# A change to a kernel

A Trainium2 kernel in Tile. Each change is traced through the code before it is run; then its result is given, and at the end why.

## The inputs

From the reference program:

~~~python
D_MODEL = 2048
BATCH = 1
SEQ = 512
DEPTH = 1
DEC_BATCH = 8
DEC_SEQ = 1
PAST_LEN = 4096
PAGE_SIZE = 128
MIX_WIDTH = D_MODEL
DN_WIDTH = MIX_WIDTH // 2
DN_HEADS = 8
DN_HEAD_DIM = DN_WIDTH // DN_HEADS
CONV_W = 4
CHUNK = 64
POOL_WIDTH = MIX_WIDTH - DN_WIDTH
POOL_WINDOWS = (2, 4, 8, 16)
N_POOL_GROUPS = len(POOL_WINDOWS)
POOL_GROUP = POOL_WIDTH // N_POOL_GROUPS
POOL_BUF = max(POOL_WINDOWS) - 1
D_FF = -(-8 * D_MODEL // (3 * 256)) * 256
IN_COLS = 4 * DN_WIDTH + 2 * DN_HEADS + POOL_WIDTH
EPS = 1e-6
kernel_name = "hymba_gdn_pool_decoder_step"
_drawn_inputs = setup_inputs
def setup_inputs(seed: int = 0) -> dict:
    key = jax.random.key(seed)
    ks = jax.random.split(key, 20)
    f32 = jnp.float32
    def nrm(k, shape, scale):
        return jax.random.normal(k, shape, f32) * scale
    x_prompt = nrm(ks[0], (BATCH, SEQ, D_MODEL), 1.0)
    x_sample = nrm(ks[1], (DEC_BATCH, DEC_SEQ, D_MODEL), 1.0)
    state_delta = nrm(ks[2], (DEPTH, DEC_BATCH, DN_HEADS, DN_HEAD_DIM, DN_HEAD_DIM), DN_HEAD_DIM ** -0.5)
    state_conv = nrm(ks[3], (DEPTH, DEC_BATCH, CONV_W - 1, 3 * DN_WIDTH), 1.0)
    state_pool = nrm(ks[4], (DEPTH, DEC_BATCH, POOL_BUF, POOL_WIDTH), 1.0)
    norm_mix = 1.0 + nrm(ks[5], (DEPTH, D_MODEL), 0.02)
    w_in = nrm(ks[6], (DEPTH, D_MODEL, IN_COLS), D_MODEL ** -0.5)
    conv_w = nrm(ks[7], (DEPTH, CONV_W, 3 * DN_WIDTH), CONV_W ** -0.5)
    a_log = jnp.log(jax.random.uniform(ks[8], (DEPTH, DN_HEADS), f32, 1.0, 16.0))
    dt = jnp.exp(jax.random.uniform(ks[9], (DEPTH, DN_HEADS), f32, math.log(1e-3), math.log(1e-1)))
    dt_bias = dt + jnp.log(-jnp.expm1(-dt))
    dn_norm = 1.0 + nrm(ks[10], (DEPTH, DN_HEAD_DIM), 0.02)
    w_pool = nrm(ks[11], (DEPTH, N_POOL_GROUPS, POOL_GROUP, POOL_GROUP), POOL_GROUP ** -0.5)
    pool_scale = 1.0 + nrm(ks[12], (DEPTH, POOL_WIDTH), 0.1)
    w_out = nrm(ks[13], (DEPTH, MIX_WIDTH, D_MODEL), (2 * DEPTH * MIX_WIDTH) ** -0.5)
    norm_ffn = 1.0 + nrm(ks[14], (DEPTH, D_MODEL), 0.02)
    w_gate_up = nrm(ks[15], (DEPTH, D_MODEL, 2 * D_FF), D_MODEL ** -0.5)
    w_down = nrm(ks[16], (DEPTH, D_FF, D_MODEL), (2 * DEPTH * D_FF) ** -0.5)
    norm_final = 1.0 + nrm(ks[17], (D_MODEL,), 0.02)
    return {"x_prompt": x_prompt, "x_sample": x_sample,
            "state_delta": state_delta, "state_conv": state_conv, "state_pool": state_pool,
            "norm_mix": norm_mix, "w_in": w_in, "conv_w": conv_w, "a_log": a_log,
            "dt_bias": dt_bias, "dn_norm": dn_norm, "w_pool": w_pool, "pool_scale": pool_scale,
            "w_out": w_out, "norm_ffn": norm_ffn, "w_gate_up": w_gate_up, "w_down": w_down,
            "norm_final": norm_final}
def setup_inputs(seed=0):
    import zlib
    import numpy as np
    out = dict(_drawn_inputs(seed))
    spreads = {}
    factors = {'dn_norm': 8.0, 'norm_ffn': 5.457, 'norm_final': 2.816}
    for name, (base, spread) in spreads.items():
        noise = np.random.default_rng([zlib.crc32(name.encode()), seed]).standard_normal(out[name].shape)
        drawn = base * np.exp(spread * noise) if base else spread * noise
        out[name] = __import__('jax').numpy.asarray(drawn.astype(out[name].dtype))
    for name, factor in factors.items():
        out[name] = (out[name] * factor).astype(out[name].dtype)
    return out
~~~

## The kernel

This version passes the check below. Parts that the changes do not touch are left out, as marked.

~~~python
from contextlib import ExitStack
import concourse.bass as bass
import concourse.tile as tile
from concourse import mybir
from concourse._compat import with_exitstack
from concourse.masks import make_identity
F32 = mybir.dt.float32
F32R = mybir.dt.float32r
I32 = mybir.dt.int32
AF = mybir.ActivationFunctionType
ALU = mybir.AluOpType
AX = mybir.AxisListType
PSUM = bass.MemoryType.PSUM
DRAM = bass.MemoryType.DRAM
P = 128
D = 2048
KT = D // P
NB = 8
SEQ = 512
NTOK = NB + SEQ
# ... lines 21 to 23 left out
FT = FF // P
EPS = 1e-6
POOLBUF = 15
CHUNKS = ((0, 264), (264, 520))
HALF = NTOK // 2
FP = FT // 2
SIZES = (7, 7, 8)
HG = 8
# ... lines 32 to 37 left out
class Weave:
# ... lines 39 to 42 left out
    def step(self):
# ... lines 44 to 56 left out
def decoder_kernel(ctx, tc, x_prompt, x_sample, state_delta, state_conv, state_pool, norm_mix, w_in,
# ... lines 58 to 63 left out
    dram = ctx.enter_context(tc.tile_pool(name="dram", bufs=1, space=DRAM))
    ps_mm = ctx.enter_context(tc.tile_pool(name="ps_mm", bufs=3, space=PSUM))
    ps_dn = ctx.enter_context(tc.tile_pool(name="ps_dn", bufs=5, space=PSUM))
    wpl = ctx.enter_context(tc.tile_pool(name="wpl", bufs=3))
# ... lines 68 to 71 left out
    c1 = c1s.enter_context(tc.tile_pool(name="c1", bufs=1, side="right"))
    def pst():
        return ps_dn.tile([P, 512], F32, tag="dn", name="dn")
# ... lines 75 to 105 left out
    mix = [mixa[:, k, :] for k in range(8)] + [mixb[:, k, :] for k in range(8)]
# ... lines 107 to 109 left out
    h_d = dram.tile([KT, P, NTOK], F32, name="h_d")
    a_d = dram.tile([FP, P, 8, HALF], F32, name="a_d")
    weave = Weave()
    def granule(view, k0, n, mcols, parts=None):
        raw = wpl.tile([P, HG * P], F32, tag="raw", name="raw")
        hi = wpl.tile([P, HG * P], F32R, tag="hi", name="hi")
        lo = wpl.tile([P, HG * P], F32R, tag="lo", name="lo")
        f = n * mcols
        def load():
            sp.dma_start(raw[:, :f].rearrange("p (k c) -> p k c", k=n), view[:, k0:k0 + n, :])
        def cut(eng, r=slice(0, f)):
            if eng is act:
                act.copy(hi[:, r], raw[:, r])
            else:
                dve.tensor_tensor(lo[:, r], raw[:, r], hi[:, r].bitcast(F32), op=ALU.subtract)
# ... lines 125 to 133 left out
    def weights(view, K, parts=None):
# ... lines 135 to 137 left out
        k0 = 0
        for n in sizes:
            hi, lo = granule(view, k0, n, P, parts)
# ... lines 141 to 144 left out
    def accumulators():
        return [ps_mm.tile([P, c1 - c0], F32, tag="mm", name="mm") for c0, c1 in CHUNKS]
    def step(acc, w, hi, lo, ci, k):
        c0, c1 = CHUNKS[ci]
# ... lines 149 to 152 left out
    def product(w, hi, lo, evict, skew=SKEW):
# ... lines 154 to 171 left out
        dve.tensor_tensor(lo, src, hi.bitcast(F32), op=ALU.subtract)
    def part(hk, half, k0=0, k1=8):
        return (mixa, mixb)[hk][:, k0:k1, HALF * half:HALF * half + HALF]
    def subtract(dst, a, b, eng=dve):
# ... lines 176 to 223 left out
    with tc.tile_pool(name="ph0", bufs=2) as ph0, tc.high_priority(offset=10 * AHEAD), tc.manual_schedule():
# ... lines 225 to 257 left out
        class Block:
# ... lines 259 to 264 left out
            def turn(self):
                self.pt = pt = pst()
                for kk in range(2):
                    for t in range(2):
                        c = 256 * kk + P * t
                        te.transpose(pt[:, c:c + P], xts[1 + 2 * self.ci + t][:, (self.k + kk) * P:(self.k + kk + 1) * P],
                                     ident)
            def fetch(self):
                act.copy(self.raw, self.pt.rearrange("p (k c) -> p k c", k=2))
# ... lines 274 to 291 left out
        hi3, lo3 = (ph0.tile([P, HG * P], F32R, name=f"{x}3", bufs=1) for x in ("hi", "lo"))
# ... lines 293 to 319 left out
        def first(ci, j):
# ... lines 321 to 324 left out
                acc_second[ci] = ps_mm.tile([P, CHUNKS[ci][1] - CHUNKS[ci][0]], F32, tag="mm", name="mm")
# ... lines 326 to 441 left out
    with ExitStack() as p1:
# ... lines 443 to 445 left out
        def d1tile(tag, shape, name, dtype=F32):
# ... lines 447 to 638 left out
        def decay(h):
# ... lines 640 to 642 left out
            for c in range(NCH):
                dve.scalar_tensor_tensor(dm[:, ck(c)], gcb[:, ck(c)], gcs[:, c, h:h + 1], mneg,
                                         op0=ALU.subtract, op1=ALU.min)
# ... lines 646 to 651 left out
        def keys(h):
            kT, nn = mixb[:, h % 4, 0:SEQ], mixb[:, 4 + h % 4, 0:SEQ]
            kd = kds[h] = d1tile("kd", [P, SEQ], "kd")
            _, dm = decay(h)
# ... lines 656 to 677 left out
            for q in range(4):
                r = slice(32 * q, 32 * q + 32)
                sp.dma_start(nd_d[h, q].rearrange("c s j -> s c j"), nn3[r, :, r])
            for q in range(4):
                r = slice(32 * q, 32 * q + 32)
                pool.memset(nn3[r, :, r], 0.0)
        def eliminate(b):
            hs = slice(4 * b, 4 * b + 4)
# ... lines 686 to 691 left out
            for t in range(31, 0, -1):
# ... lines 693 to 697 left out
                dve.tensor_tensor(u[:, 0:t, t:32], u[:, 0:t, t:32], tv, op=ALU.subtract)
# ... lines 699 to 703 left out
        def delta(h, qT, vT):
# ... lines 705 to 716 left out
            act.copy(xt_, xp)
# ... lines 718 to 752 left out
            S = None
            for c in range(NCH):
# ... lines 755 to 767 left out
                act.copy(W, wp[:, 0:P])
# ... lines 769 to 771 left out
                S2 = d1tile("S", [P, P], "S")
                if S is None:
                    dve.tensor_copy(S2, dp[:, 0:P])
                else:
                    dve.scalar_tensor_tensor(S2, S, egl[:, c, h:h + 1], dp[:, 0:P], op0=ALU.mult, op1=ALU.add)
                    te.matmul(op_[:, ck(c)], qts[:, ck(c)], S, start=True, stop=False)
                te.matmul(op_[:, ck(c)], aq[:, ck(c)], W, start=(S is None), stop=True)
                S = S2
# ... lines 780 to 792 left out
        def gate(h, on):
# ... lines 794 to 797 left out
            dve.scalar_tensor_tensor(mix[h][:, NB:NTOK], otp, dnw, mix[h][:, NB:NTOK], op0=ALU.mult, op1=ALU.mult)
# ... lines 799 to 836 left out
        def sample_out():
# ... lines 838 to 847 left out
            dve.tensor_tensor(us, vv, ks, op=ALU.subtract)
# ... lines 849 to 869 left out
        def conv_out():
            for half in range(2):
                pt = pst()
                te.transpose(pt[:96, 0:P], ccs[:, 4 * half:4 * half + 4, :].rearrange("p b t -> p (b t)"), ident)
                st = d1tile("st", [P, P], "st")
                dve.tensor_copy(st[:96, :], pt[:96, 0:P])
                for b in range(4):
                    act.dma_start(nc_sample[0, 4 * half + b, 2, :].rearrange("(t p) -> t p", p=P),
                                 st[24 * b:24 * b + 24, :])
# ... lines 879 to 881 left out
            st = d1tile("st", [P, P], "st")
            dve.tensor_copy(st[:72, :], pt[:72, 0:P])
            sp.dma_start(nc_prompt[0, 0].rearrange("j (t p) -> (j t) p", p=P), st[:72, :])
        def z_tile(h):
            w = weights(win_view(3072 + h * P), KT)
            def evict(ci, c0, c1, acc):
                act.activation(mix[h][:, c0:c1], acc, AF.Silu)
            product(w, xhk, xlk, evict)
        wpv = w_pool[0].rearrange("g (k p) c -> p g k c", p=P)
        def pool_tile(t, operands):
# ... lines 892 to 896 left out
            def evict(ci, c0, c1, acc):
                if ci == 0:
                    act.copy(pe0[:, 15:15 + 256], acc[:, NB:264])
                    act.copy(pcs[:, :, t], acc[:, 0:NB])
                else:
                    act.copy(pe0[:, 15 + 256:15 + 512], acc)
# ... lines 903 to 906 left out
            while d < win:
                lo = 15 - (win - 2 * d)
                nxt = d1tile("g3", [P, 528], "pes")
                dve.tensor_tensor(nxt[:, lo:527], cur[:, lo:527], cur[:, lo - d:527 - d], op=ALU.add)
# ... lines 911 to 913 left out
            pw = d1tile("s2", [P, NTOK], "pw")
            dve.scalar_tensor_tensor(pw[:, NB:NTOK], cur[:, 15:527], 1.0 / win, pe0[:, 15:527],
                                     op0=ALU.mult, op1=ALU.subtract)
            dve.tensor_tensor(pw[:, 0:NB], spv[:, :, t], pcs[:, :, t], op=ALU.add)
            dve.scalar_tensor_tensor(pw[:, 0:NB], pw[:, 0:NB], 1.0 / win, pcs[:, :, t],
                                     op0=ALU.mult, op1=ALU.subtract)
            hi, lo = operands(t)
            split(hi, lo, pw)
        def pool_mix(gi, dh, dl):
            hi, lo = granule(wpv[:, gi], 0, 2, 256)
            yield 1
            for mo in range(2):
                w = [(hi[:, k, mo * P:(mo + 1) * P], lo[:, k, mo * P:(mo + 1) * P]) for k in range(2)]
                m = 8 + 2 * gi + mo
                for ci, (c0, c1) in enumerate(CHUNKS):
                    acc = {ci: pst()[:, :c1 - c0]}
                    for k in range(2):
                        step(acc, w, dh, dl, ci, k)
                    with tc.high_priority(offset=AHEAD):
                        act.activation(mix[m][:, c0:c1], acc[ci], AF.Copy, scale=pscale(m - 8))
                    yield 1
        def pool_out():
            pt = pst()
            te.transpose(pt[:64, 0:P], pcs.rearrange("p b t -> p (b t)"), ident)
            st = d1tile("st", [P, P], "st")
            dve.tensor_copy(st[:64, :], pt[:64, 0:P])
            for b in range(NB):
                act.dma_start(np_sample[0, b, 14, :].rearrange("(t p) -> t p", p=P), st[8 * b:8 * b + 8, :])
# ... lines 942 to 944 left out
            st = d1tile("st", [P, P], "st")
            dve.tensor_copy(st[:120, :], pt[:120, 0:P])
            sp.dma_start(np_prompt[0, 0].rearrange("j (t p) -> (j t) p", p=P), st[:120, :])
        def qv_tiles(h):
            utf = utfs[h % 2].rearrange("p a c j -> p (a c) j")
            for q in range(4):
                r = slice(32 * q, 32 * q + 32)
# ... lines 952 to 958 left out
        for b in range(2):
            for h in range(4 * b, 4 * b + 4):
                qkv_tile(1, h, mixb[:, h % 4, 0:SEQ],
                         {0: ext_first, 1: ext_second}.get(h))
# ... lines 963 to 977 left out
        def operands(t):
            gi = t // 2
            if gi not in splits:
                tags = ("ext", "ext") if gi == 3 else (("aq", "vs"), ("qts", "xt_"))[gi % 2]
                dh = [d1tile(x, [P, NTOK], "dh", F32R) for x in tags]
                dl = [d1tile("kd", [P, NTOK], "dl", F32R) for _ in range(2)]
# ... lines 984 to 990 left out
        order = [*range(8), 14, 15, 12, 13, 10, 11, 8, 9]
        subtract(part(0, 1), part(0, 1), part(0, 0))
        for k in order[:14]:
            split(xhk[k], xlk[k], mix[k])
        w = weights(w_out[0].rearrange("(k p) c -> p k c", p=P)[:, :, 8 * P:9 * P], KT)
        acc_out = [ps_mm.tile([P, HALF], F32, tag="mm", name="mm") for _ in range(3)]
        def step_out(i, half):
            k = order[i]
            (wh, wl), c = w[k], slice(HALF * half, HALF * half + HALF)
# ... lines 1000 to 1004 left out
        for i in range(KT + SKEW):
            if i == 14:
                weave.finish(1)
                for k in order[14:]:
                    split(xhk[k], xlk[k], mix[k])
# ... lines 1010 to 1013 left out
            weave.step()
        mixed(2, 8)
        mixed(0, 2)
    pres.close()
    c1s.close()
    def stacked(name, bufs=1, side="left"):
        stack = ExitStack()
        return stack, stack.enter_context(tc.tile_pool(name=name, bufs=bufs, side=side, reuse_waits="tile"))
    f12s, f12 = stacked("f12", side="right")
    def form_tiles(pool_, name):
        return tuple(pool_.tile([P, 8, HALF], F32R, name=name + x) for x in "hl")
    b11, b21 = form_tiles(f12, "b11"), form_tiles(f12, "b21")
    t4s, t4p = stacked("t4p", side="right")
    sc0s, sc0 = stacked("sc0", side="right")
    p2as, p2a = stacked("p2a", side="right")
    sqa = p2a.tile([P, NTOK], F32, name="sqa")
    rb2 = p2a.tile([P, NTOK], F32, name="rb2")
    p2s, p2 = stacked("p2", side="right")
    cm = p2.tile([P, 3, HALF], F32, name="cmo")
    wov = w_out[0].rearrange("(k p) c -> p k c", p=P)
    forms = {"B11": (xh[:, 0:8, 0:HALF], xl[:, 0:8, 0:HALF]), "B21": (xh[:, 8:16, 0:HALF], xl[:, 8:16, 0:HALF]),
             "B22": (xh[:, 8:16, HALF:], xl[:, 8:16, HALF:]), "T1": (xh[:, 0:8, HALF:], xl[:, 0:8, HALF:]),
             "T2": b11, "T3": b21, "T4": form_tiles(t4p, "t4o")}
    wgv = w_gate_up[0].rearrange("(k p) c -> p k c", p=P)
    FORM = {"M1": ("A11", "B11"), "M2": ("A12", "B21"), "M3": ("S4", "B22"), "M4": ("A22", "T4"),
            "M5": ("S1", "T1"), "M6": ("S2", "T2"), "M7": ("S3", "T3")}
    FIRST = ("M1", "M2", "M4", "M7", "M6", "M5", "M3")
    LASTLY = ("M1", "M7", "M6", "M5", "M3", "M2", "M4")
    STEADY = ("M1", "M4", "M7", "M6", "M5", "M2", "M3")
    fb = mixb.rearrange("p k c -> p (k c)")
    quarters = mixa[:, 0:4, :].rearrange("p k c -> p (k c)").rearrange("p (q c) -> p q c", q=8)
    rows = [mix[m] for m in (4, 5, 10, 11, 12, 13, 14, 15)]
    def load_raw(src, t=None):
        if t is None:
            t = wpl.tile([P, HG * P], F32, tag="raw", name="raw")
        t = t[:, :src.shape[1] * P]
        sp.dma_start(t.rearrange("p (k c) -> p k c", c=P), src)
        return t
    def cut_raw(raw, pool_=wpl):
        n = raw.shape[1]
        hi = pool_.tile([P, HG * P], F32R, tag="hi", name="hi")[:, :n]
        lo = pool_.tile([P, HG * P], F32R, tag="lo", name="lo")[:, :n]
        act.copy(hi, raw)
        dve.tensor_tensor(lo, raw, hi.bitcast(F32), op=ALU.subtract)
        return [x.rearrange("p (k c) -> p k c", c=P) for x in (hi, lo)]
    def passes(acc, w, form, start=True, stop=True, ks=None):
        (wh, wl), (xf, xg) = w, forms[form]
        for k in ks or range(wh.shape[1]):
            te.matmul(acc, wh[:, k, :], xf[:, k, :], start=start and k == 0, stop=False)
            te.matmul(acc, wh[:, k, :], xg[:, k, :], start=False, stop=False)
            te.matmul(acc, wl[:, k, :], xf[:, k, :], start=False, stop=stop and k == wh.shape[1] - 1)
    class Pair:
        def __init__(self, view, out):
            self.view, self.out, self.raw, self.w, self.bank, self.between = view, out, {}, {}, {}, {}
        def load(self, name, t=None):
            self.raw[name] = load_raw(self.view(int(name[1]) - 1, int(name[2]) - 1), t)
        def cut(self, name, pool_=wpl):
            self.w[name] = cut_raw(self.raw[name], pool_)
        def add(self, name):
            r = self.raw
            a, b, dst, op = {"S3": ("A11", "A21", "A21", ALU.subtract), "S2": ("A22", "S3", "A22", ALU.subtract),
                             "S1": ("S2", "A11", "A11", ALU.add), "S4": ("A12", "S2", "A12", ALU.subtract)}[name]
            r[name] = r[dst]
            dve.tensor_tensor(r[name], r[a], r[b], op=op)
        def multiply(self, n):
            self.bank[n] = self.take()
            w, form = FORM[n]
            k0 = 0
            for k, task in self.between.get(n, ()):
                if k > k0:
                    passes(self.bank[n], self.w[w], form, stop=False, ks=range(k0, k))
                task()
                k0 = k
            passes(self.bank[n], self.w[w], form, ks=range(k0, self.w[w][0].shape[1]))
        def take(self):
            return pst()[:, :HALF]
        def combine(self, n):
            m1, u2, u3 = (cm[:, q, :] for q in range(3))
            b = self.bank
            if n == "M1":
                act.copy(m1, b[n])
            elif n == "M6":
                dve.tensor_tensor(u2, m1, b[n], op=ALU.add)
                dve.tensor_tensor(u3, u2, b["M7"], op=ALU.add)
                self.out(1, 0, u3, b["M4"])
            elif n == "M5":
                self.out(1, 1, u3, b[n])
                dve.tensor_tensor(u2, u2, b[n], op=ALU.add)
            elif n == "M2":
                self.out(0, 0, m1, b[n])
            elif n == "M3":
# ... lines 1105 to 1132 stand in the diff
            self.to, self.done = to, done
        def take(self):
            return ps_mm.tile([P, HALF], F32, tag="mm", name="mm")
        def add(self, name):
            r = self.raw
            a, b, dst, op = {"S3": ("A11", "A21", "A21", ALU.subtract), "S2": ("A22", "S3", "S3", ALU.subtract),
                             "S1": ("S2", "A11", "A11", ALU.add), "S4": ("A12", "S2", "S2", ALU.subtract)}[name]
            r[name] = r[dst]
            dve.tensor_tensor(r[name], r[a], r[b], op=op)
        def combine(self, n):
            m1, u2, u3 = (cm[:, q, :] for q in range(3))
            p = self.bank[n]
            def add(x, a, b=None):
                dve.tensor_tensor(x, a, x if b is None else b, op=ALU.add)
            if n == "M1":
                act.copy(m1, p)
                add(self.to(0, 0), m1)
            elif n == "M7":
                add(u3, p, m1)
            elif n == "M6":
                add(u3, p)
                add(u2, p, m1)
                add(self.to(1, 1), u3)
                add(self.to(1, 0), u3)
            elif n == "M5":
                add(self.to(1, 1), p)
                self.done(1, 1)
                add(u2, p)
                add(self.to(0, 1), u2)
            elif n == "M3":
                add(self.to(0, 1), p)
                self.done(0, 1)
            elif n == "M2":
                add(self.to(0, 0), p)
                self.done(0, 0)
# ... lines 1168 to 1174 stand in the diff
        for i, (q, n) in enumerate(steps):
            j = i % 7
            hook(q, j)
            if q + 1 < len(pairs):
# ... lines 1179 to 1198 stand in the diff
        act.activation(sg[:, i, c], sg[:, i, c], AF.Silu)
    def up_out(i, half, a, b):
        dve.tensor_tensor(quarters[:, 4 + 2 * i + half, :], a, b, op=ALU.add)
    def ffn_pair(fp, up):
        return Pair(lambda i, j: wgv[:, 8 * j:8 * j + 8, up * FF + (2 * fp + i) * P:up * FF + (2 * fp + i + 1) * P],
                    up_out if up else gate_out)
    gu = [ffn_pair(fp, up) for fp in range(FP) for up in range(2)]
    def gated(fp):
        dve.tensor_tensor(quarters[:, 0:4, :], quarters[:, 4:8, :],
                          sg.rearrange("p i (h c) -> p (i h) c", h=2), op=ALU.mult)
    def to_dram(fp):
        q = quarters
        pool.tensor_tensor(q[:, 4:8:2, :], q[:, 1:4:2, :], q[:, 0:2, :], op=ALU.subtract)
        pool.tensor_tensor(q[:, 5, :], q[:, 3, :], q[:, 4, :], op=ALU.subtract)
        pool.tensor_tensor(q[:, 7, :], q[:, 2, :], q[:, 5, :], op=ALU.subtract)
        pool.dma_start(a_d[fp], q)
    def sample_state(i):
        h, hf = divmod(i, 2)
        bs = slice(4 * hf, 4 * hf + 4)
# ... lines 1218 to 1232 left out
    def roots(half):
        pn = pst()
        for j, t0 in enumerate((0, P, HALF - P)):
            te.matmul(pn[:, 2 * j:2 * j + 2], sqa[:, HALF * half + t0:HALF * half + t0 + P], ones[:, 0:2],
# ... lines 1237 to 1243 left out
    def diagonals(rv):
        dg = p2a.tile([P, HALF], F32, tag="dg", name="dg", bufs=1)
        for j, (t0, n) in enumerate(((0, P), (P, P), (2 * P, HALF - 2 * P))):
            dve.tensor_scalar(dg[:, t0:t0 + n], ident[:, P - n:P], rv[:, j:j + 1], None, op0=ALU.mult)
        return dg
    def spread(half, dg):
        pb = pst()[:, :HALF]
        te.matmul(pb, ones, dg, start=True, stop=True)
        act.copy(rb2[:, HALF * half:HALF * half + HALF], pb)
# ... lines 1253 to 1256 left out
    def normed(hk, half, k0, k1, eng=dve):
        x, rb = part(hk, half, k0, k1), rb2[:, HALF * half:HALF * half + HALF]
        eng.tensor_tensor(x, x, rb.rearrange("p (o c) -> p o c", o=1).broadcast_to([P, k1 - k0, HALF]), op=ALU.mult)
    def mix_t1(k0, k1, eng=dve):
        x = part(0, 0, k0, k1)
        eng.tensor_tensor(x, part(0, 1, k0, k1), x, op=ALU.subtract)
    def cut_form(name, src, k0=0, k1=8):
        hi, lo = forms[name]
        cuts = [slice(k, k + 2) for k in range(k0, k1, 2)]
        for r in cuts:
            act.copy(hi[:, r, :], src[:, r, :])
        for r in cuts:
            dve.tensor_tensor(lo[:, r, :], src[:, r, :], hi[:, r, :].bitcast(F32), op=ALU.subtract)
    clock, ready, weigh = [0], [], []
    def out_pair(m0):
        def out(i, half, a, b):
            x = mix[m0 + i][:, HALF * half:HALF * half + HALF]
            dve.tensor_tensor(x, x, a, op=ALU.add)
            dve.tensor_tensor(x, x, b, op=ALU.add)
            if half:
                ready.append((m0 + i, clock[0]))
        return Pair(lambda i, j: wov[:, 8 * j:8 * j + 8, (m0 + i) * P:(m0 + i + 1) * P], out)
    def squares_out(now=False):
        while ready and (now or ready[0][1] + 1 < clock[0]):
            m, _ = ready.pop(0)
            sq = p2.tile([P, NTOK], F32, tag="sq", name="sq")
            act.activation(sq, mix[m], AF.Square)
            pool.dma_start(h_d[m], mix[m])
            (dve if now else pool).tensor_tensor(sqa, sqa, sq, op=ALU.add)
            weigh.append((m, clock[0] + 3))
        while weigh and (now or weigh[0][1] <= clock[0]):
            m, _ = weigh.pop(0)
            act.activation(mix[m], mix[m], AF.Copy, scale=nffn(m))
    PAIRS = (10, 12, 0, 2, 4, 6)
    ops = [out_pair(m) for m in PAIRS]
    last = out_pair(KT - 2)
    r21o = fb[:, 6 * NTOK:6 * NTOK + HG * P]
    xr = p2.tile([P, NTOK], F32, name="xr")
    sp.dma_start(xr, xs_d[8])
    raw9 = [load_raw(wov[:, 8 * k:8 * k + 8, 9 * P:10 * P]) for k in range(2)]
    ops[0].load("A11")
    w9 = [cut_raw(raw9[0]), cut_raw(raw9[1], sc0)]
    ops[0].load("A22")
    ops[0].load("A12")
    for k0 in (0, 6):
        for x in ("T2", "T4"):
            cut_form(x, part(1, int(x == "T2")), k0, k0 + 2)
    ops[0].load("A21", r21o)
    pool.dma_start(mix[9], xs_d[9])
    acc9 = [pst()[:, :HALF] for _ in range(3)]
    def add9(*parts):
        for x, c in parts:
            dve.tensor_tensor(mix[9][:, halves[c]], mix[9][:, halves[c]], acc9[x], op=ALU.add)
    passes(acc9[0], w9[0], "B11")
    ops[0].cut("A11")
    for x in ("T2", "T4"):
        cut_form(x, part(1, int(x == "T2")), 2, 6)
    for m in (10, 11):
        pool.dma_start(mix[m], xs_d[m])
    ops[0].cut("A22")
    ops[0].add("S3")
    halves = slice(0, HALF), slice(HALF, NTOK)
    for c in halves:
        dve.tensor_tensor(xr[:, c], xr[:, c], acc_out[0], op=ALU.add)
    for half, c in enumerate(halves):
        dve.tensor_tensor(mix[8][:, c], xr[:, c], acc_out[1 + half], op=ALU.add)
    act.activation(sqa, mix[8], AF.Square)
    pool.dma_start(h_d[8], mix[8])
    weigh.append((8, 0))
    add9((0, 0), (0, 1))
    passes(acc9[2], w9[0], "T1", stop=False)
    ops[0].add("S2")
    passes(acc9[1], w9[1], "B21")
    ops[0].cut("S3")
    add9((1, 0))
    passes(acc9[2], w9[1], "B22", start=False)
    cut_form("T3", part(0, 1))
    add9((2, 1))
    ready.append((9, 2))
    def between(q, j):
        clock[0] += 1
        squares_out()
        if j == 0 and q + 1 < len(ops):
            for m in (PAIRS[q + 1], PAIRS[q + 1] + 1):
                pool.dma_start(mix[m], xs_d[m])
        if q == len(ops) - 1:
            for x in {0: ("+A21",), 2: ("+A11",), 3: ("+A12",), 4: ("+A22",), 5: ("A11",), 6: ("A21",)}.get(j, ()):
                if x[0] == "+":
                    last.load(x[1:], r21o if x == "+A21" else None)
                else:
# ... lines 1347 to 1353 stand in the diff
    w = last.w
    def place(pair, name, hold):
        hi, lo = (hold.rearrange("p k c -> p (k c)")[:, j * HG * P:(j + 1) * HG * P] for j in range(2))
        raw = pair.raw[name]
        act.copy(hi, raw)
        dve.tensor_tensor(lo, raw, hi.bitcast(F32), op=ALU.subtract)
        pair.w[name] = [x.rearrange("p (k c) -> p k c", c=P) for x in (hi, lo)]
    def high(name, src, k):
        act.copy(forms[name][0][:, k:k + 2, :], src[:, k:k + 2, :])
    def low(name, src, k):
        hi, lo = forms[name]
        dve.tensor_tensor(lo[:, k:k + 2, :], src[:, k:k + 2, :], hi[:, k:k + 2, :].bitcast(F32), op=ALU.subtract)
    def stream(name, src, make, lag=1):
# ... lines 1367 to 1372 left out
    def minus(dst, a, b):
        def make(k):
            r = slice(k, k + 2)
            dve.tensor_tensor(dst[:, r, :], a[:, r, :], b[:, r, :], op=ALU.subtract)
        return make
    def add_to(i, half, acc):
        x = mix[KT - 2 + i][:, HALF * half:HALF * half + HALF]
        dve.tensor_tensor(x, x, acc, op=ALU.add)
    def finish(i, half, acc):
        c = slice(HALF * half, HALF * half + HALF)
        add_to(i, half, acc)
        sq = p2.tile([P, NTOK], F32, tag="sq", name="sq")[:, c]
        act.activation(sq, mix[KT - 2 + i][:, c], AF.Square)
        act.dma_start(h_d[KT - 2 + i][:, c], mix[KT - 2 + i][:, c])
# ... lines 1387 to 1389 left out
    last.cut("A12")
    gu[0].load("A21")
    passes(acc_a[0], w["A11"], "B11")
    last.cut("A22", sc0)
    gu[1].load("A11")
    passes(acc_a[1], w["A21"], "B11")
# ... lines 1396 to 1399 left out
    place(gu[0], "A11", forms["T4"][0])
    gu[1].load("A21")
    passes(acc_b[0], w["A12"], "B21")
    total(*finish(0, 0, acc_b[0]))
    place(gu[0], "A21", forms["T4"][1])
    gu[0].load("A12")
    passes(acc_b[1], w["A22"], "B21")
    total(*finish(1, 0, acc_b[1]))
    weighted(0)
    passes(acc_c[0], w["A11"], "T1", stop=False, ks=range(6))
    rv = roots(0)
    passes(acc_c[0], w["A11"], "T1", stop=False, ks=range(6, 8))
    passes(acc_c[1], w["A21"], "T1", stop=False, ks=range(5))
    spread(0, diagonals(rv))
    gu[1].cut("A11")
    gu[0].load("A22")
    passes(acc_c[1], w["A21"], "T1", stop=False, ks=range(5, 8))
    passes(acc_c[0], w["A12"], "B22", start=False)
    forms["B11"], held = b11, forms["T4"]
    stream("B11", part(0, 0), lambda k: normed(0, 0, k, k + 2))
    total(*finish(0, 1, acc_c[0]))
    passes(acc_c[1], w["A22"], "B22", start=False)
    total(*finish(1, 1, acc_c[1]))
    gu[1].cut("A21")
    gu[1].load("A12")
    normed(1, 0, 0, 2)
    weighted(1)
    xs_.close()
    p2s.close()
    cms, cmp_ = stacked("cmp")
    cm = cmp_.tile([P, 3, HALF], F32, name="cm")
    sg = cmp_.tile([P, 2, NTOK], F32, name="sg")
    fls = {}
    for x in ("B22", "T1", "T2", "T3"):
        fls[x], fl = stacked("fl" + x)
        forms[x] = form_tiles(fl, x)
    forms["B21"] = b21
    def two():
        return [pst()[:, :HALF] for _ in range(2)]
    c0 = [ps_mm.tile([P, HALF], F32, tag="mm", name="mm") for _ in range(2)]
    a0 = two()
    halves = slice(0, HALF), slice(HALF, NTOK)
    w0, w1 = gu[0].w, gu[1].w
    passes(a0[0], w0["A11"], "B11")
# ... lines 1444 to 1446 left out
    passes(a0[1], w0["A21"], "B11", ks=range(7))
    dg = diagonals(rv)
    spread(1, dg)
    for k in range(0, 8, 2):
        high("B21", part(1, 0), k)
        low("B21", part(1, 0), k)
    passes(a0[1], w0["A21"], "B11", ks=range(7, 8))
    gu[0].cut("A12")
    gu[1].load("A22")
    a1 = two()
    passes(a1[0], w1["A11"], "B11")
    for j in range(2):
        for c in halves:
            act.copy(sg[:, j, c], a0[j])
    gu[0].cut("A22", sc0)
    gu[2].load("A11")
    passes(a1[1], w1["A21"], "B11")
# ... lines 1464 to 1466 left out
    stream("T1", part(0, 0), t1)
    for j in range(2):
        act.copy(cm[:, j, :], a1[j])
    h0 = two()
    passes(h0[0], w0["A12"], "B21")
    passes(h0[1], w0["A22"], "B21")
    stream("B22", part(1, 1), lambda k: normed(1, 1, k, k + 2))
    for j in range(2):
        gate_out(j, 0, sg[:, j, halves[0]], h0[j])
    passes(c0[0], w0["A11"], "T1", stop=False)
    passes(c0[1], w0["A21"], "T1", stop=False)
    c1 = [ps_mm.tile([P, HALF], F32, tag="mm", name="mm"), pst()[:, :HALF]]
    passes(c1[0], w1["A11"], "T1", stop=False)
    passes(c1[1], w1["A21"], "T1", stop=False)
    stream("T3", part(0, 1), minus(part(0, 1), part(1, 1), part(0, 1)))
    gu[1].cut("A12")
    gu[2].load("A22")
    place(gu[1], "A22", held[0])
    passes(c0[0], w0["A12"], "B22", start=False)
    passes(c0[1], w0["A22"], "B22", start=False)
    stream("T2", part(1, 1), minus(part(1, 1), part(1, 1), part(0, 0)))
    for j in range(2):
        gate_out(j, 1, sg[:, j, halves[1]], c0[j])
    gu[2].cut("A11")
    h1 = two()
    passes(h1[0], w1["A12"], "B21")
    passes(c1[0], w1["A12"], "B22", start=False)
    passes(h1[1], w1["A22"], "B21")
    passes(c1[1], w1["A22"], "B22", start=False)
    p2as.close()
    sc0s.close()
    t4s.close()
    fls["T4"], fl = stacked("flT4")
    t4h = fl.tile([P, 8, HALF], F32R, name="T4h")
    flls, fll = stacked("fll", side="right")
    forms["T4"] = (t4h, fll.tile([P, 8, HALF], F32R, name="T4l"))
    stream("T4", part(1, 0), minus(part(1, 0), part(1, 0), part(1, 1)))
    gu[2].load("A21", fb[:, 0:1024])
    gu[2].add("S3")
    up_out(0, 0, cm[:, 0, :], h1[0])
    gu[2].cut("A22")
    gu[2].load("A12")
    up_out(0, 1, cm[:, 0, :], c1[0])
    gu[2].cut("S3")
    gu[2].add("S2")
    up_out(1, 0, cm[:, 1, :], h1[1])
# ... lines 1513 to 1547 stand in the diff
            if not first:
                adding.append((sq[:, c0:c1], sq2[:, c0:c1]))
    def add_up(eng=dve):
        while adding:
            sq, total = adding.pop(0)
            eng.tensor_tensor(total, total, sq, op=ALU.add)
    def down_pair(part_, mp):
        q0, q1 = sum(SIZES[:part_]), sum(SIZES[:part_ + 1])
        def view(i, j):
            return wdq[:, q0:q1, j, (2 * mp + i) * P:(2 * mp + i + 1) * P]
        def to(i, half):
            return mix[2 * mp + i][:, HALF * half:HALF * half + HALF]
        def out(i, half, a, b):
            x = to(i, half)
            dve.tensor_tensor(x, x, a, op=ALU.add)
            dve.tensor_tensor(x, x, b, op=ALU.add)
            if half and part_ == len(SIZES) - 1:
                ready.append((2 * mp + i, 0, NTOK, clock[0]))
        def done(i, half):
            m, c = 2 * mp + i, slice(HALF * half, HALF * half + HALF)
            add_up()
            sq = wdp.tile([P, NTOK], F32, tag="sq", name="sq")[:, c]
            act.activation(sq, mix[m][:, c], AF.Square)
            act.activation(mix[m][:, c], mix[m][:, c], AF.Copy, scale=nfin(m))
            dve.tensor_tensor(sq2[:, c], sq2[:, c], sq, op=ALU.add)
        if part_ == len(SIZES) - 1 and mp == ORDER[-1]:
            return LastPair(view, to, done)
        return Pair(view, out)
# ... lines 1576 to 1618 stand in the diff
            to_dram(q // 2)
        if q % 2 == 1 and j in (0, 3) and q < 32:
            next(states[q // 2])
    rv, fins, smps = {}, [], {}
    def tile_(t):
        return slice(NB + P * t, NB + P * t + P)
    def token_roots(tiles, samples=False):
        pn = pst()
        n = len(tiles) + samples
        for j, t in enumerate(tiles):
            te.matmul(pn[:, 2 * j:2 * j + 2], sq2[:, tile_(t)], ones[:, 0:2], start=True, stop=True)
        if samples:
            ss = smps["ss"] = wdp.tile([P, P], F32, tag="sq", name="sqs")
# ... lines 1632 to 1634 left out
        sv = wdp.tile([P, 3], F32, tag="sv", name="sv", bufs=2)
        rs = wdp.tile([P, 3], F32, tag="rv", name="rv", bufs=2)
# ... lines 1637 to 1641 left out
    def tokens(t, pairs=((2, 3), (1, 0))):
        for pair in pairs:
            ot = (fins[0][1] if fins else wpl).tile([P, HG * P], F32, tag="ot" if fins else "raw", name="ot")
            for kg in pair:
                pt = pst()
                for kk in range(4):
                    te.transpose(pt[:, kk * P:(kk + 1) * P], mix[4 * kg + kk][:, tile_(t)], ident)
                o = ot[:, 512 * (kg % 2):512 * (kg % 2) + 512]
                if kg % 2 == 0:
                    act.activation(o, pt, AF.Copy, scale=rv[t])
                else:
                    dve.tensor_scalar(o, pt, rv[t], None, op0=ALU.mult)
            sp.dma_start(y_prompt[0][P * t:P * t + P, 512 * min(pair):512 * (max(pair) + 1)], ot)
    def sample_rows():
        xs = fins[0][1].tile([P, P], F32, name="xs", bufs=1)
        for m in range(2):
            dve.tensor_copy(xs.rearrange("p (b k) -> p k b", b=NB)[:, 8 * m:8 * m + 8, :], (mixa, mixb)[m][:, :, 0:NB])
        pt = pst()
        te.transpose(pt[:, 0:P], xs, ident)
        o = fins[0][1].tile([P, P], F32, name="os", bufs=1)
# ... lines 1662 to 1690 stand in the diff
    tokens(3)
    token_roots((0, 1), True)
    tokens(0)
    sample_rows()
    tokens(1)
    fins[0][0].close()
    for x in ("T1", "B22"):
        fls[x].close()
    cms.close()
    for x in (wds, flls, f12s):
        x.close()
_INS = ['x_prompt', 'x_sample', 'state_delta', 'state_conv', 'state_pool', 'norm_mix', 'w_in', 'conv_w',
        'a_log', 'dt_bias', 'dn_norm', 'w_pool', 'pool_scale', 'w_out', 'norm_ffn', 'w_gate_up', 'w_down',
# ... lines 1704 to 1707 left out
def kernel(**inputs):
# ... lines 1709 to 1715 left out
    for name in _INS:
        a = _np.ascontiguousarray(inputs[name])
        arrays[f"in_{name}_dram"] = a
        args.append(nc.dram_tensor(f"in_{name}_dram", a.shape, _mybir.dt.from_np(a.dtype), kind="ExternalInput").ap())
    for i, (shape, dtype) in enumerate(_OUTS):
        dt = _mybir.dt.from_np(_np.dtype(dtype))
        args.append(nc.dram_tensor(f"out_{i}_dram", shape, dt, kind="ExternalOutput").ap())
# ... lines 1723 to 1726 left out
~~~

## The check

Each version is built for the chip and then run in the instruction-level simulator with its race detector on. The run must end, and the outputs must be finite and agree with the reference within bounds. A version can fail by a data race, a semaphore race, a deadlock, NaN or inf, wrong values, a read of memory that it has not written, or a refusal by the build. The simulator fills memory that was never written with NaN and refuses most reads of bytes that still belong to an earlier tile. Tile gives a tile its slot at its first write; tiles of one tag take their slots in the order in which the code first writes them, while other ready work may be reordered; a deadlock over slots is found when the kernel is built. The race detector takes semaphore waits and drains, with what follows from them, as order. Queue order serves between TensorE's matmuls and transposes, except in the row-tile case below; on another engine it does not order a compute instruction's write after an earlier compute instruction's read, whatever the distance. It also counts as data races, when nothing orders them, two engines on one PSUM bank and 32-partition quadrant, reads included; two matmuls from different row tiles of one tiling mode into one bank and quadrant; and two Pool instructions in which different Q7 cores both read or both write the same 16 partitions, the cores being counted from each operand's start partition. A wait on an engine's compute instruction covers its earlier compute instructions. Most reads of SBUF or PSUM bytes last written under another tensor's name are refused, padding included.

## Change 1, to the kernel above

~~~diff
--- before.py
+++ after.py
@@ -1105,28 +1105,34 @@
                 self.out(0, 1, u2, b[n])
         def plain(self, hook):
             w = self.w
-            a, (b0, *c) = [pst()[:, :HALF] for _ in range(2)], [pst()[:, :HALF] for _ in range(3)]
+            a, c0 = [ps_mm.tile([P, HALF], F32, tag="mm", name="mm") for _ in range(2)], ps_mm.tile(
+                [P, HALF], F32, tag="mm", name="mm")
+            m = cm[:, 0, :], cm[:, 2, :]
+            hook(0)
             passes(a[0], w["A11"], "B11")
+            hook(1)
             passes(a[1], w["A21"], "B11")
-            hook(0)
-            for i in range(2):
-                act.copy(cm[:, i, :], a[i])
-            passes(b0, w["A12"], "B21")
-            passes(c[0], w["A11"], "T1", stop=False)
-            self.cut("A22")
-            hook(1)
-            self.out(0, 0, cm[:, 0, :], b0)
-            passes(c[1], w["A21"], "T1", stop=False)
+            act.copy(m[0], a[0])
             hook(2)
-            passes(c[0], w["A12"], "B22", start=False)
-            b1 = pst()[:, :HALF]
-            passes(b1, w["A22"], "B21")
+            passes(c0, w["A11"], "T1", stop=False)
+            act.copy(m[1], a[1])
             hook(3)
-            self.out(0, 1, cm[:, 0, :], c[0])
-            self.out(1, 0, cm[:, 1, :], b1)
-            passes(c[1], w["A22"], "B22", start=False)
+            c1 = pst()[:, :HALF]
+            passes(c1, w["A21"], "T1", stop=False)
             hook(4)
-            self.out(1, 1, cm[:, 1, :], c[1])
+            b = [pst()[:, :HALF] for _ in range(2)]
+            passes(b[0], w["A12"], "B21")
+            hook(5)
+            passes(b[1], w["A22"], "B21")
+            self.out(0, 0, m[0], b[0])
+            hook(6)
+            passes(c0, w["A12"], "B22", start=False)
+            self.out(1, 0, m[1], b[1])
+            hook(7)
+            passes(c1, w["A22"], "B22", start=False)
+            self.out(0, 1, m[0], c0)
+            hook(8)
+            self.out(1, 1, m[1], c1)
     class LastPair(Pair):
         def __init__(self, view, to, done):
             super().__init__(view, None)
@@ -1168,7 +1174,13 @@
             elif n == "M4":
                 add(self.to(1, 0), p)
                 self.done(1, 0)
-    def strassen(pairs, r21, hook, extra, order=FIRST):
+    def fourth(extra):
+        n = [0]
+        def where():
+            n[0] += 1
+            return extra if n[0] % 4 == 1 else wpl
+        return where
+    def strassen(pairs, r21, hook, where, order=FIRST):
         steps = [(q, n) for q in range(len(pairs)) for n in (order if q == len(pairs) - 1 else STEADY)]
         def block(i):
             return (pairs[steps[i][0]], FORM[steps[i][1]][0]) if i < len(steps) else (None, "")
@@ -1179,20 +1191,19 @@
                 swap = q + 2 == len(pairs) and order is FIRST
                 name = {0: "A21", 2: "A11", 3: "A12" if swap else "A22", 4: "A22" if swap else "A12"}.get(j)
                 if name:
-                    pairs[q + 1].load(name, r21 if name == "A21" else None)
+                    pairs[q + 1].load(name, r21(q + 1) if name == "A21" else None)
             (p, name), (p4, name4) = block(i + 3), block(i + 4)
-            pool_ = extra if i % 4 == 0 else wpl
             lastly = isinstance(p4 or p, LastPair)
             if name4 in ("S1", "S2", "S3") and not lastly:
                 p4.add(name4)
             if name and (name != "S4" or lastly):
-                p.cut(name, pool_)
+                p.cut(name, where())
             if name4 == "S4" or name4[:1] == "S" and lastly:
                 p4.add(name4)
             pairs[q].multiply(n)
             pairs[q].combine(n)
             if name == "S4" and not lastly:
-                p.cut(name, pool_)
+                p.cut(name, where())
     def gate_out(i, half, a, b):
         c = slice(HALF * half, HALF * half + HALF)
         dve.tensor_tensor(sg[:, i, c], a, b, op=ALU.add)
@@ -1347,7 +1358,7 @@
                     last.cut(x)
             if j == 5:
                 gu[0].load("A11")
-    strassen(ops, r21o, between, sc0, STEADY)
+    strassen(ops, lambda q: r21o, between, fourth(sc0), STEADY)
     for m in (KT - 2, KT - 1):
         pool.dma_start(mix[m], xs_d[m])
     acc_a, acc_b, acc_c = ([pst()[:, :HALF] for _ in range(2)] for _ in range(3))
@@ -1513,35 +1524,22 @@
     up_out(1, 1, cm[:, 1, :], c1[1])
     QUARTER = ("B11", "B12", "B21", "B22", "T1", "T2", "T3", "T4")
     wdq = w_down[0].rearrange("(q j p) c -> p q j c", j=2, p=P)
-    stage, spare, staged = [], [], {}
     def fetch(name, part_):
-        n = SIZES[part_]
-        staged[name] = []
-        for r in range(0, n, 2):
-            k = min(2, n - r)
-            if part_ == 0:
-                st = rows[len(spare) % len(rows)]
-                spare.append(name)
-            else:
-                st = stage[-1][1].tile([P, NTOK], F32, tag="st", name="st", bufs=7)
-            st = st.rearrange("p (k c) -> p k c", k=2)[:, 0:k, :]
-            fp = sum(SIZES[:part_]) + r
-            pool.dma_start(st, a_d[fp:fp + k, :, QUARTER.index(name), :].rearrange("k p c -> p k c"))
-            staged[name].append((r, st))
-    def fill(name, part_):
-        if name not in staged:
-            fetch(name, part_)
+        n, fp = SIZES[part_], sum(SIZES[:part_])
+        pool.dma_start(forms[name][1][:, 0:n, :].bitcast(F32),
+                       a_d[fp:fp + n, :, QUARTER.index(name), :].rearrange("k p c -> p k c"))
+    def fill(name, part_, k0=0, k1=8):
         hi, lo = forms[name]
-        for r, st in staged.pop(name):
-            k = st.shape[1]
-            act.copy(hi[:, r:r + k, :], st)
-            dve.tensor_tensor(lo[:, r:r + k, :], st, hi[:, r:r + k, :].bitcast(F32), op=ALU.subtract)
+        for k in range(k0, min(k1, SIZES[part_]), 2):
+            r = slice(k, min(k + 2, SIZES[part_]))
+            act.copy(hi[:, r, :], lo[:, r, :].bitcast(F32))
+            dve.tensor_tensor(lo[:, r, :], lo[:, r, :].bitcast(F32), hi[:, r, :].bitcast(F32), op=ALU.subtract)
     adding = []
     def squares(now=False):
         if ready and (now or ready[0][3] < clock[0]):
             m, c0, c1, _ = ready.pop(0)
             x = mix[m][:, c0:c1]
-            first = m == 2 * ORDER[0]
+            first = m == 2 * ORDER[0] + 1
             sq = sq2 if first else wdp.tile([P, NTOK], F32, tag="sq", name="sq")
             act.activation(sq[:, c0:c1], x, AF.Square)
             act.activation(x, x, AF.Copy, scale=nfin(m))
@@ -1576,43 +1574,40 @@
     ORDER = (3, 2, 5, 6, 7, 4, 0, 1)
     dps = [[down_pair(part_, mp) for mp in ORDER] for part_ in range(len(SIZES))]
     r21s = fb[:, 0:HG * P], sg.rearrange("p i c -> p (i c)")[:, 0:HG * P]
-    TAIL = {0: ("+A21",), 2: ("+A11",), 3: ("+A12",), 4: ("+A22",), 5: ("A11",), 6: ("A21",)}
-    LAST = {0: ("+A11", "+A21", "+A12", "T3"), 1: ("+A22", "B11"), 2: ("A11",), 3: ("T1", "A21"), 4: ("A12", "B21", "<B22")}
-    HEAD = {0: ("B22", "+A11", "+A22", "+A21"), 1: ("+A12",), 2: ("A11", "S3", "T2"), 3: ("A22",), 4: ("-S3", "S2")}
-    def turn(events, p, r21, part_=0):
+    TAIL = {0: ("+A21",), 2: ("+A11", "<T4"), 3: ("+A12", "<T3"), 4: ("+A22", "<T2"), 5: ("A11",), 6: ("A21", "T4")}
+    LAST = {0: ("n+A11", "n+A21", "T3"), 1: ("A12",), 2: ("n+A22", "A22", "<B11", "T2"), 3: ("n+A12", "nS3", "nA11"),
+            4: ("<T1", "nA22"), 5: ("B11",), 6: ("<B21",), 7: ("n-S3", "nS2", "T1"), 8: ("<B22",)}
+    HEAD = {1: ("B21:0",), 2: ("B21:4",), 3: ("B22:0",), 4: ("B22:4",)}
+    xcs, xcp = stacked("xc")
+    where = fourth(xcp)
+    def turn(events, part_, last=None, next_=None, r21=None):
         for x in events:
+            p = last
+            if x[0] == "n":
+                p, x = next_, x[1:]
             if x[0] == "+":
                 p.load(x[1:], r21 if x == "+A21" else None)
             elif x[0] in "A-":
-                p.cut(x.strip("-"))
+                p.cut(x.strip("-"), where())
             elif x[0] == "S":
                 p.add(x)
             elif x[0] == "<":
                 fetch(x[1:], part_)
+            elif x[-2] == ":":
+                k = int(x[-1])
+                fill(x[:-2], part_, k, k + 4)
             else:
                 fill(x, part_)
-    def run(pairs, r21, hook=None, order=FIRST, last=None):
-        if stage:
-            stage.pop()[0].close()
+    def run(pairs, r21, hook=None, order=FIRST, last=None, part_=0):
         def during(q, j):
             if hook:
                 hook(q, j)
             if last and q == len(pairs) - 1:
-                turn(TAIL.get(j, ()), last, r21)
-        xcs, xcp = stacked("xc")
-        strassen(pairs, r21, during, xcp, order)
-        xcs.close()
-        stage.append(stacked("st"))
-    def cross(part_, last, done=None, then=None):
-        r21, r21_ = r21s if part_ == 0 else r21s[1:] * 2
-        last.cut("A12")
-        fill("T4", part_)
-        last.plain(lambda step: turn(LAST[step], dps[part_][0], r21, part_))
-        if done:
-            done()
-        dps[part_][0].plain(lambda step: turn(HEAD[step], dps[part_][1], r21_, part_))
-        if then:
-            then()
+                turn(TAIL.get(j, ()), part_, last, None, r21(q + 1))
+        strassen(pairs, r21, during, where, order)
+    def cross(part_, last):
+        r21 = r21s[part_ > 0]
+        last.plain(lambda step: turn(LAST.get(step, ()), part_, last, dps[part_][0], r21))
     def hidden(q, j):
         if j == 1 and q % 2 == 0:
             gated(q // 2)
@@ -1662,29 +1657,37 @@
         dve.tensor_scalar(o, pt[:, 0:P], rv["s"], None, op0=ALU.mult)
         sp.dma_start(y_sample.rearrange("b s (k p) -> (b s k) p", p=P), o)
     def sums(q, j):
-        add_up(pool if q < 6 else dve)
+        add_up(pool if q < 7 else dve)
         squares()
         clock[0] += 1
     sss, ssp = stacked("ss", 2, "right")
     states = [sample_state(i) for i in range(16)]
-    run(gu[2:-1], r21s[0], hidden, STEADY, gu[-1])
+    run(gu[2:-1], lambda q: r21s[0], hidden, STEADY, gu[-1])
     sss.close()
     for m in (6, 7):
         pool.dma_start(mix[m], h_d[m])
-    cross(0, gu[-1], lambda: gated(FP - 1), lambda: to_dram(FP - 1))
-    for mp in ORDER[1:]:
-        for m in (2 * mp, 2 * mp + 1):
-            pool.dma_start(mix[m], h_d[m])
+    cross(0, gu[-1])
+    gated(FP - 1)
+    to_dram(FP - 1)
+    def heading(part_, hook=None):
+        def during(q, j):
+            if q == 0:
+                turn(HEAD.get(j, ()), part_)
+            if part_ == 0 and j == 1:
+                for m in (2 * ORDER[q + 1], 2 * ORDER[q + 1] + 1):
+                    pool.dma_start(mix[m], h_d[m])
+            if hook:
+                hook(q, j)
+        return during
     for part_ in range(1, len(SIZES)):
-        run(dps[part_ - 1][1:-1], r21s[1], None, STEADY, dps[part_ - 1][-1])
+        run(dps[part_ - 1][:-1], lambda q: r21s[1], heading(part_ - 1), STEADY, dps[part_ - 1][-1], part_)
         cross(part_, dps[part_ - 1][-1])
-    stage.pop()[0].close()
     wds, wdp = stacked("wd", side="right")
     sq2 = wdp.tile([P, NTOK], F32, name="sq2")
     lastp = dps[-1][-1]
     lastp.between["M4"] = [(0, lambda: token_roots((2, 3))), (4, lambda: tokens(2))]
-    run(dps[-1][1:], r21s[1], sums, LASTLY)
-    stage.pop()[0].close()
+    run(dps[-1], lambda q: r21s[1], heading(len(SIZES) - 1, sums), LASTLY)
+    xcs.close()
     for x in ("T4", "T3", "T2"):
         fls[x].close()
     fins.append(stacked("fin", 6))
~~~

### Trace

1. Hunks in order.
- `plain`: nine hooks instead of five. Banks a0, a1, c0 come from `ps_mm`; c1, b0, b1 come from `ps_dn`. The saved products move to `cm[:, 0]` and `cm[:, 2]`.
- `fourth(extra)` is a counter that picks the pool of each cut. `strassen` takes `where` and a callable `r21`.
- The first `strassen` call is adapted.
- `fetch` now DMAs straight into the lo half of a form, and `fill` splits it in place. The stage tiles are gone, and `first` names `2 * ORDER[0] + 1`.
- The TAIL, LAST and HEAD tables, `turn`, `run` and `cross` change, and `xc` is opened once.
- The driver changes: `sums` uses q < 7, `heading` appears, pair 0 of each part runs in `strassen`, and `xcs.close()` comes near the end.

2. First `strassen` call. Was the pool choice changed? Before, it was `i % 4 == 0`. Every step i up to the last three makes exactly one cut (S4 after the multiply, the others before), so n = i + 1 and `n[0] % 4 == 1` picks the same steps. `last.cut(x)` in `between` still defaults to `wpl`. The assignment is identical.

3. hi/lo slots in the long run. Three `wpl` slots plus one `xc` slot form a ring of four if cuts are strictly counted. `gu[2:-1]` has 41 pairs, so 287 steps and 284 cuts. The prior cuts A11, A22, S3 fill `wpl`.
- At i=0, S2 is n=1 and goes to xc. i=1 takes A11's slot after M1.
- In the last pair, n=281..284 are S2, S1, A12, S4.
- TAIL j=5 cuts A11, n=285, into xc: old S2, read by M6 at j=3.
- j=6 cuts A21, n=286: old S1, read by M5 at j=4.
- `plain` hook 1 cuts A12, n=287: old A12, M2 at j=5. Hook 2 cuts A22, n=288: old S4, M3 at j=6.
- Hook 3 cuts next A11, n=289, xc: the last pair's A11, whose readers a[0] and c0 stand before hook 3.
- Hook 4 cuts next A22, n=290: A21, whose readers a[1] and c1 stand before hook 4.
- Hook 7 cuts S3, n=291: A12, whose readers b[0] and the c0 B22 pass stand before hook 7.
- Next run, i=0 cuts S2, n=292: A22, last read by the c1 B22 pass after hook 7.
Every slot's last reader precedes the new writer in code, so no slot cycle arises. Each later part repeats this residue-independent ring.

4. Raw slots, three in `wpl`. The steady load order is A11, A22, A12, whose last uses are: S1 cut at j=1, S2 read by the S4 add at j=2, S4 cut at j=3. TAIL loads A11 at j=2, A12 at j=3, A22 at j=4, each after its slot frees. In `plain`, n+A11 at hook 0 reuses A11, cut at TAIL j=5. n+A22 at hook 2 reuses A12, cut at hook 1. n+A12 at hook 3 reuses A22, and the tuple at 2 has "A22" cut already. In the next run A11 loads at j=2, after S1's cut at j=1. These close.

5. A21 outside the ring. In `cross(0)`, n+A21 goes to `r21s[0]`, mixb rows 0 and 1, after the last A21's cut. S3 is cut at hook 7 and read by nS2 there. The run then loads pair 1's A21 into `sg` at q=0 j=0. Is `sg` still wanted? `gated(FP - 1)` reads it, and stands before the run, so Tile orders the load after it. mix[8] and mix[9] are reloaded at q=4 (`ORDER[5]` = 4), long after S3 was used. In later parts both live in `sg`, with cut before load.

6. Arithmetic order of next pair 0. nS3 = A11 − A21 before anything alters A11. A22 is cut at hook 4 before S2 overwrites it at hook 7. Step 0 of `strassen` then adds S1 = S2 + A11 with A11 already cut. A12 is cut at i=2 before the S4 add. M1, M4 and M7 find A11, A22 and S3 in `w`. All keys exist.

7. Forms: is one overwritten before its last product? STEADY uses T4 at j=1, T3 at j=2, T2 at j=3. The fetches are T4 at j=2, T3 at j=3, T2 at j=4. `plain` reads B11 until before hook 2 (`<B11`), T1 until before hook 4 (`<T1`), B21 until before hook 6 (`<B21`), B22 until before hook 8 (`<B22`). Fills: T4 j=6, T3 hook 0, T2 hook 2, B11 hook 5, T1 hook 7, B21 at q=0 j=1,2 (used at j=5), B22 at j=3,4 (used at j=6). With size 7, `B21:4` gives slices 4:6 and 6:7; product loops stop at 7. Part 2 covers 14..21, and a_d[21] is written by `to_dram(FP - 1)` before its fetch. The part numbers match: TAIL and LAST use the new part, and heading uses the part being run.

8. Split in place. `act.copy(hi, lo.bitcast(F32))` reads what the DMA wrote under the same tensor. `tensor_tensor` then writes lo over its own first input at equal addresses; it has no 2-port mode, so the overlap is elementwise. The DMA moves F32 to F32, so no cast is asked of it; it is on Pool anyway. From the lo half the matmuls read only the F32R results of the DVE. Whether a builder check on F32R operands looks at the older F32 write is not shown; the last writer is a rounding one.

9. PSUM. a0, a1, c0 are three tiles for three `mm` slots, written in that order; c1, b0, b1 are written in creation order among five `dn` slots. The A11·T1 bank stays open across other products but in its own bank, as c1 does. `m[0]` and `m[1]` are copied before the outs that read them, and cm[:, 2]'s older reader in `combine` is tracked. The products: out(0,1) = A11B11 + A11T1 + A12B22, out(1,1) likewise with A21 and A22. Right.

10. Mix rows. 6 and 7 load before `cross(0)`; heading loads `ORDER[q + 1]` at j=1 for q=0..6, index at most 7. Rows 0 to 3 hold `quarters`, freed by `to_dram(FP - 1)` in code before q=5. Each is loaded before its first add at M6 or later.

11. Squares. With pair 0 now Strassen, M5 (j=4) makes out(1,1), so m=7 is ready first, then m=6 at M3. `first = m == 2 * ORDER[0] + 1` is 7, so sq2 is fully written before any addition. out(1,0) for m=7 came at M6. The LastPair is now q=7, where `add_up` turns to DVE; token roots for tiles 2, 3 follow done(1,1) and done(0,1).

12. Stacks. Left: cm, B22, T1, T2, T3, T4, xc; `xcs.close()` precedes T4, T3, T2. Right: ss closes before wd opens. The stage tiles are gone, and xc was already open in each run.

13. Weighing: no fault follows from the printed lines. The riskiest new access is the Pool DMA into `forms[name][1]` while that form still feeds products; the hook placement in `plain` and TAIL, always after the last pass in code, closes it through Tile's tracking. The remaining doubt is a build check on F32 writes into F32R tiles. The forecast is a pass.

Verdict before the run: it passes the check (chance of passing: 80 in 100).

### Result

The version passed the check. It also gave the right result on a Trainium2 chip.

## Why change 1 passed

A near version read memory that it had not written, or went out of bounds:

~~~text
RuntimeError: Attempt to read data for sbuf tensor sq2_23398 (id: 2010) accessed memory that's potentially conflicting with
  - ub_16957 (line 1231, id: 1532)
  - s0_17416 (line 1229, id: 1567)
~~~

From that version to this one:

~~~diff
--- before.py
+++ after.py
@@ -1540,5 +1540,5 @@
             m, c0, c1, _ = ready.pop(0)
             x = mix[m][:, c0:c1]
-            first = m == 2 * ORDER[0]
+            first = m == 2 * ORDER[0] + 1
             sq = sq2 if first else wdp.tile([P, NTOK], F32, tag="sq", name="sq")
             act.activation(sq[:, c0:c1], x, AF.Square)
~~~

The weakest place is the first write of `sq2`. It starts as the squares of one named row, and every other row is added to it.

Before the change, pair 0 of the last part went through `plain`, whose `self.out(0, 1, ...)` precedes `self.out(1, 1, ...)`. Row 6 was therefore appended to `ready` first. `run(dps[-1], ...)` now sends that pair through `strassen` in STEADY order. M5 at j=4 calls `out(1, 1)` and appends row 7. Row 6 follows only with M3 at j=6. With `first = m == 2 * ORDER[0] + 1`, row 7 goes straight into `sq2` at the j=6 hook, before `add_up` has any addition to issue.

The near version tests for row 6. There row 7 gets a `wdp` tile and queues an addition, which `add_up` issues at q=1, j=0. Row 6 writes `sq2` only at q=1, j=1. The addition thus reads `sq2` while its bytes belong to closed tiles, as the message says: `sq2` against `ub` and `s0`. The reading instruction is not named; it is likely this addition.

The deciding rule comes from the check's text and the message: most reads of bytes still owned by an earlier tile are refused. The order comes from the code.

The trace in hindsight. Step 11 decided it: it recounted the new completion order, row 7 at M5 and row 6 at M3, and tied `first` to row 7. Step 13 called the Pool DMA into the lo form the riskiest access instead, yet the near version's failure lay at step 11. The doubt about a build check on F32 writes into F32R tiles, left open in steps 8 and 13, is settled by the accepted build, and the chip run gave the right result.

To carry over. When a change alters the order in which rows finish, and one row initialises a running sum that the others add to, recompute which row finishes first and check that the initialising test names it.
